# Finer batches for the expert-row gather: two rows per batch, a separate diagonal ring, a prefetch lead of two batches and a rescaled pacing table

A Trainium2 kernel in raw Bass, reviewed for correctness before it was run.

## The reference

~~~python
import math
import jax, jax.numpy as jnp
from jax import lax
import numpy as np
D_MODEL = 1024
BATCH = 1
SEQ = 512
DEPTH = 2
CHUNK = 64
RMS_EPS = 1e-6
SSM_GROUP = 16
SSM_WIDTH = D_MODEL // 4
SSM_GROUPS = SSM_WIDTH // SSM_GROUP
SSM_STATE = 64
GMLP_HEADS = 4
GMLP_HEAD_DIM = 64
GMLP_WIDTH = GMLP_HEADS * GMLP_HEAD_DIM
GMLP_BLOCK = 128
ATT_HEADS = 8
ATT_HEAD_DIM = 64
ATT_WIDTH = ATT_HEADS * ATT_HEAD_DIM
KV_RANK = 128
IDX_HEADS = 4
IDX_DIM = 64
TOPK_MAX = 256
Q_BLOCK = 128
MIX_WIDTH = SSM_WIDTH + GMLP_WIDTH + ATT_WIDTH
IN_SIZES = (SSM_WIDTH, GMLP_WIDTH, GMLP_WIDTH, ATT_WIDTH, KV_RANK, IDX_HEADS * IDX_DIM, IDX_DIM, IDX_HEADS)
IN_WIDTH = sum(IN_SIZES)
IN_SPLITS = [sum(IN_SIZES[:i + 1]) for i in range(len(IN_SIZES) - 1)]
PEER_HEADS = 8
PEER_KEY_DIM = 128
PEER_N_KEYS = 128
PEER_N_EXPERTS = PEER_N_KEYS * PEER_N_KEYS
PEER_TOPK = 16
PEER_TOKEN_BLOCK = 128
kernel_name = "hybrid_s5_gmlp_dsa_peer_adaln"
def rms_norm(x, g):
    xf = x.astype(jnp.float32)
    y = xf * lax.rsqrt(jnp.mean(xf * xf, axis=-1, keepdims=True) + RMS_EPS)
    return (y * g.astype(jnp.float32)).astype(x.dtype)
def ssm_mixer(u, a_re_log, a_im, b_re, b_im, c_re, c_im, d_skip, log_dt, w_glu, b_glu):
    f32 = jnp.float32
    Bsz, L, _ = u.shape
    uf = u.astype(f32)
    ug = uf.reshape(Bsz, L, SSM_GROUPS, SSM_GROUP)
    lam_re = -jnp.exp(a_re_log.astype(f32))
    lam_im = a_im.astype(f32)
    dt = jnp.exp(log_dt.astype(f32))[:, None]
    mag = jnp.exp(lam_re * dt)
    abar_re = mag * jnp.cos(lam_im * dt)
    abar_im = mag * jnp.sin(lam_im * dt)
    den = lam_re * lam_re + lam_im * lam_im
    p = abar_re - 1.0
    q = abar_im
    f_re = (p * lam_re + q * lam_im) / den
    f_im = (q * lam_re - p * lam_im) / den
    br = b_re.astype(f32)
    bi = b_im.astype(f32)
    bb_re = f_re[..., None] * br - f_im[..., None] * bi
    bb_im = f_re[..., None] * bi + f_im[..., None] * br
    bu_re = jnp.einsum('gph,blgh->blgp', bb_re, ug)
    bu_im = jnp.einsum('gph,blgh->blgp', bb_im, ug)
    a_re_t = jnp.broadcast_to(abar_re, bu_re.shape)
    a_im_t = jnp.broadcast_to(abar_im, bu_re.shape)
    def combine(left, right):
        a1r, a1i, b1r, b1i = left
        a2r, a2i, b2r, b2i = right
        return (a1r * a2r - a1i * a2i,
                a1r * a2i + a1i * a2r,
                a2r * b1r - a2i * b1i + b2r,
                a2r * b1i + a2i * b1r + b2i)
    _, _, s_re, s_im = lax.associative_scan(combine, (a_re_t, a_im_t, bu_re, bu_im), axis=1)
    y = (jnp.einsum('ghp,blgp->blgh', c_re.astype(f32), s_re)
         - jnp.einsum('ghp,blgp->blgh', c_im.astype(f32), s_im))
    y = y.reshape(Bsz, L, SSM_WIDTH) + d_skip.astype(f32) * uf
    yg = jax.nn.gelu(y)
    out = yg * jax.nn.sigmoid(yg @ w_glu.astype(f32) + b_glu.astype(f32))
    return out.astype(u.dtype)
def gmlp_mixer(u, v, w_sp, b_sp):
    Bsz, L, _ = u.shape
    nb = L // GMLP_BLOCK
    vf = v.reshape(Bsz, nb, GMLP_BLOCK, GMLP_HEADS, GMLP_HEAD_DIM).astype(jnp.float32)
    mu = jnp.mean(vf, axis=-1, keepdims=True)
    var = jnp.mean(jnp.square(vf - mu), axis=-1, keepdims=True)
    vn = ((vf - mu) * lax.rsqrt(var + RMS_EPS)).astype(v.dtype)
    chunk_id = jnp.arange(GMLP_BLOCK) // CHUNK
    mask = chunk_id[:, None] >= chunk_id[None, :]
    w = jnp.where(mask[None], w_sp, 0.0)
    mixed = jnp.einsum('hts,bnshd->bnthd', w, vn) + b_sp.T[None, None, :, :, None]
    out = u.reshape(Bsz, nb, GMLP_BLOCK, GMLP_HEADS, GMLP_HEAD_DIM) * mixed
    return out.reshape(Bsz, L, GMLP_WIDTH)
def dsa_mixer(q, c_kv, q_idx, k_idx, w_idx, w_uk, w_uv):
    f32 = jnp.float32
    Bsz, L = q.shape[0], q.shape[1]
    topk = min(TOPK_MAX, L // 4)
    nqb = L // Q_BLOCK
    slopes = jnp.exp2(-8.0 * (jnp.arange(ATT_HEADS, dtype=f32) + 1.0) / ATT_HEADS)
    q_abs = jnp.einsum('blhd,hdr->blhr', q, w_uk) * (ATT_HEAD_DIM ** -0.5)
    w_scaled = w_idx * (IDX_HEADS ** -0.5)
    key_chunk = jnp.arange(L) // CHUNK
    b_ix = jnp.arange(Bsz)[:, None, None]
    def to_blocks(a):
        return jnp.moveaxis(a.reshape((Bsz, nqb, Q_BLOCK) + a.shape[2:]), 1, 0)
    def block_fn(args):
        qa, qi, wi, qpos = args
        s = jnp.einsum('bthd,bsd->bths', qi, k_idx) * (IDX_DIM ** -0.5)
        score = jnp.einsum('bth,bths->bts', wi, jax.nn.relu(s)).astype(f32)
        adm = key_chunk[None, :] <= (qpos // CHUNK)[:, None]
        score = jnp.where(adm[None], score, -jnp.inf)
        sel_score, sel = lax.top_k(score, topk)
        valid = jnp.isfinite(sel_score)
        kv = c_kv[b_ix, sel]
        logits = jnp.einsum('bthr,btkr->bthk', qa, kv).astype(f32)
        dist = jnp.abs(qpos[None, :, None] - sel).astype(f32)
        logits = logits - slopes[None, None, :, None] * dist[:, :, None, :]
        logits = jnp.where(valid[:, :, None, :], logits, -jnp.inf)
        probs = jax.nn.softmax(logits, axis=-1).astype(kv.dtype)
        return jnp.einsum('bthk,btkr->bthr', probs, kv)
    qpos_blocks = jnp.arange(L).reshape(nqb, Q_BLOCK)
    o = lax.map(block_fn, (to_blocks(q_abs), to_blocks(q_idx), to_blocks(w_scaled), qpos_blocks))
    o = jnp.moveaxis(o, 0, 1).reshape(Bsz, L, ATT_HEADS, KV_RANK)
    out = jnp.einsum('blhr,hrd->blhd', o, w_uv)
    return out.reshape(Bsz, L, ATT_WIDTH)
def peer_ffn(h, w_q, sub_k1, sub_k2, peer_u, peer_v):
    f32 = jnp.float32
    Bsz, L, D = h.shape
    half = PEER_KEY_DIM // 2
    q = (h @ w_q).reshape(Bsz, L, PEER_HEADS, 2, half)
    s1 = jnp.einsum('blhd,nd->blhn', q[..., 0, :], sub_k1).astype(f32)
    s2 = jnp.einsum('blhd,nd->blhn', q[..., 1, :], sub_k2).astype(f32)
    v1, i1 = lax.top_k(s1, PEER_TOPK)
    v2, i2 = lax.top_k(s2, PEER_TOPK)
    ncand = PEER_TOPK * PEER_TOPK
    cand = (v1[..., :, None] + v2[..., None, :]).reshape(Bsz, L, PEER_HEADS, ncand)
    cand_idx = (i1[..., :, None] * PEER_N_KEYS + i2[..., None, :]).reshape(Bsz, L, PEER_HEADS, ncand)
    top_s, pos = lax.top_k(cand, PEER_TOPK)
    experts = jnp.take_along_axis(cand_idx, pos, axis=-1)
    gates = jax.nn.softmax(top_s, axis=-1).astype(h.dtype)
    n_tok = Bsz * L
    nb = n_tok // PEER_TOKEN_BLOCK
    hk = PEER_HEADS * PEER_TOPK
    hb = h.reshape(nb, PEER_TOKEN_BLOCK, D)
    eb = experts.reshape(nb, PEER_TOKEN_BLOCK, hk)
    gb = gates.reshape(nb, PEER_TOKEN_BLOCK, hk)
    def block_fn(args):
        hx, e, g = args
        act = jax.nn.gelu(jnp.einsum('tkd,td->tk', peer_u[e], hx))
        return jnp.einsum('tk,tkd->td', g * act, peer_v[e])
    out = lax.map(block_fn, (hb, eb, gb))
    return out.reshape(Bsz, L, D)
def setup_inputs(seed: int = 0) -> dict:
    key = jax.random.key(seed)
    ks = iter(jax.random.split(key, 40))
    D = D_MODEL
    NL = DEPTH
    def nrm(shape, scale):
        return jax.random.normal(next(ks), shape, jnp.float32) * scale
    x = nrm((BATCH, SEQ, D), 1.0)
    c = nrm((BATCH, D), 1.0)
    norm1_g = 1.0 + nrm((NL, D), 0.02)
    norm2_g = 1.0 + nrm((NL, D), 0.02)
    w_mod = nrm((NL, D, 6 * D), 0.5 * D ** -0.5)
    b_mod = nrm((NL, 6 * D), 0.02)
    w_in = nrm((NL, D, IN_WIDTH), D ** -0.5)
    ssm_a_re_log = math.log(0.5) + nrm((NL, SSM_GROUPS, SSM_STATE), 0.01)
    ssm_a_im = math.pi * jnp.arange(SSM_STATE, dtype=jnp.float32)[None, None, :] + nrm((NL, SSM_GROUPS, SSM_STATE), 0.01)
    ssm_b_re = nrm((NL, SSM_GROUPS, SSM_STATE, SSM_GROUP), (2 * SSM_GROUP) ** -0.5)
    ssm_b_im = nrm((NL, SSM_GROUPS, SSM_STATE, SSM_GROUP), (2 * SSM_GROUP) ** -0.5)
    ssm_c_re = nrm((NL, SSM_GROUPS, SSM_GROUP, SSM_STATE), 2.0 * SSM_STATE ** -0.5)
    ssm_c_im = nrm((NL, SSM_GROUPS, SSM_GROUP, SSM_STATE), 2.0 * SSM_STATE ** -0.5)
    ssm_d = nrm((NL, SSM_WIDTH), 0.5)
    ssm_log_dt = jax.random.uniform(next(ks), (NL, SSM_GROUPS), jnp.float32, math.log(1e-3), math.log(1e-1))
    ssm_w_glu = nrm((NL, SSM_WIDTH, SSM_WIDTH), SSM_WIDTH ** -0.5)
    ssm_b_glu = nrm((NL, SSM_WIDTH), 0.02)
    gmlp_w_sp = nrm((NL, GMLP_HEADS, GMLP_BLOCK, GMLP_BLOCK), 0.05)
    gmlp_b_sp = 1.0 + nrm((NL, GMLP_HEADS, GMLP_BLOCK), 0.02)
    kv_norm_g = 1.0 + nrm((NL, KV_RANK), 0.02)
    w_uk = nrm((NL, ATT_HEADS, ATT_HEAD_DIM, KV_RANK), KV_RANK ** -0.5)
    w_uv = nrm((NL, ATT_HEADS, KV_RANK, ATT_HEAD_DIM), KV_RANK ** -0.5)
    w_out = nrm((NL, MIX_WIDTH, D), MIX_WIDTH ** -0.5)
    peer_w_q = nrm((NL, D, PEER_HEADS * PEER_KEY_DIM), D ** -0.5)
    peer_k1 = nrm((NL, PEER_N_KEYS, PEER_KEY_DIM // 2), (PEER_KEY_DIM // 2) ** -0.5)
    peer_k2 = nrm((NL, PEER_N_KEYS, PEER_KEY_DIM // 2), (PEER_KEY_DIM // 2) ** -0.5)
    peer_u = nrm((NL, PEER_N_EXPERTS, D), D ** -0.5)
    peer_v = nrm((NL, PEER_N_EXPERTS, D), 0.3)
    final_g = 1.0 + nrm((D,), 0.02)
    return {"x": x, "c": c, "norm1_g": norm1_g, "norm2_g": norm2_g, "w_mod": w_mod, "b_mod": b_mod,
            "w_in": w_in, "ssm_a_re_log": ssm_a_re_log, "ssm_a_im": ssm_a_im, "ssm_b_re": ssm_b_re,
            "ssm_b_im": ssm_b_im, "ssm_c_re": ssm_c_re, "ssm_c_im": ssm_c_im, "ssm_d": ssm_d,
            "ssm_log_dt": ssm_log_dt, "ssm_w_glu": ssm_w_glu, "ssm_b_glu": ssm_b_glu,
            "gmlp_w_sp": gmlp_w_sp, "gmlp_b_sp": gmlp_b_sp, "kv_norm_g": kv_norm_g, "w_uk": w_uk,
            "w_uv": w_uv, "w_out": w_out, "peer_w_q": peer_w_q, "peer_k1": peer_k1, "peer_k2": peer_k2,
            "peer_u": peer_u, "peer_v": peer_v, "final_g": final_g}
def reference(x, c, norm1_g, norm2_g, w_mod, b_mod, w_in, ssm_a_re_log, ssm_a_im, ssm_b_re, ssm_b_im,
              ssm_c_re, ssm_c_im, ssm_d, ssm_log_dt, ssm_w_glu, ssm_b_glu, gmlp_w_sp, gmlp_b_sp,
              kv_norm_g, w_uk, w_uv, w_out, peer_w_q, peer_k1, peer_k2, peer_u, peer_v, final_g):
    Bsz, L, _ = x.shape
    c_act = jax.nn.silu(c)
    for l in range(DEPTH):
        mod = c_act @ w_mod[l] + b_mod[l]
        sh1, sc1, g1, sh2, sc2, g2 = jnp.split(mod[:, None, :], 6, axis=-1)
        h = rms_norm(x, norm1_g[l]) * (1.0 + sc1) + sh1
        proj = h @ w_in[l]
        u_a, u_b, v_b, q, ckv, qi, ki, wi = jnp.split(proj, IN_SPLITS, axis=-1)
        y_a = ssm_mixer(u_a, ssm_a_re_log[l], ssm_a_im[l], ssm_b_re[l], ssm_b_im[l], ssm_c_re[l],
                        ssm_c_im[l], ssm_d[l], ssm_log_dt[l], ssm_w_glu[l], ssm_b_glu[l])
        y_b = gmlp_mixer(u_b, v_b, gmlp_w_sp[l], gmlp_b_sp[l])
        y_c = dsa_mixer(q.reshape(Bsz, L, ATT_HEADS, ATT_HEAD_DIM), rms_norm(ckv, kv_norm_g[l]),
                        qi.reshape(Bsz, L, IDX_HEADS, IDX_DIM), ki, wi, w_uk[l], w_uv[l])
        mix = jnp.concatenate([y_a, y_b, y_c], axis=-1)
        x = x + g1 * (mix @ w_out[l])
        h = rms_norm(x, norm2_g[l]) * (1.0 + sc2) + sh2
        x = x + g2 * peer_ffn(h, peer_w_q[l], peer_k1[l], peer_k2[l], peer_u[l], peer_v[l])
    return rms_norm(x, final_g)
_drawn_inputs = setup_inputs
def setup_inputs(seed=0):
    import zlib
    import numpy as np
    out = dict(_drawn_inputs(seed))
    spreads = {}
    factors = {'norm2_g': 4.541,
     'ssm_a_re_log': 64.0,
     'ssm_a_im': 3.188,
     'ssm_b_re': 3.951,
     'ssm_b_im': 4.426,
     'ssm_c_re': 11.869,
     'ssm_c_im': 10.66,
     'ssm_log_dt': 3.597,
     'ssm_w_glu': 5.136,
     'ssm_b_glu': 24.69,
     'gmlp_b_sp': 7.116,
     'kv_norm_g': 7.329,
     'final_g': 19.527}
    for name, (base, spread) in spreads.items():
        noise = np.random.default_rng([zlib.crc32(name.encode()), seed]).standard_normal(out[name].shape)
        drawn = base * np.exp(spread * noise) if base else spread * noise
        out[name] = __import__('jax').numpy.asarray(drawn.astype(out[name].dtype))
    for name, factor in factors.items():
        out[name] = (out[name] * factor).astype(out[name].dtype)
    return out
~~~

## The kernel before

This version passed the check below.

Parts that the change does not touch are left out, as marked.

~~~python
import math
from contextlib import ExitStack
import concourse.bass as bass
from concourse import mybir
F32 = mybir.dt.float32
I32 = mybir.dt.int32
U32 = mybir.dt.uint32
ALU = mybir.AluOpType
ACT = mybir.ActivationFunctionType
AXX = mybir.AxisListType.X
D = 1024
T = 128
SEQ = 512
NB = SEQ // T
DEPTH = 2
KT = D // 128
EPS = 1e-6
IN_W = 1732
AH, AHD, RANK = 8, 64, 128
IH = 4
TOPK = 128
PH, PK, NKEY = 8, 16, 128
HK = PH * PK
NEXP = NKEY * NKEY
NR = 8
GB = 4
NBAT = HK // GB
AHEAD = NR // GB
NEG = -1e30
GONE = -3e38
GELU_A, GELU_S = 0.044715, math.sqrt(2.0 / math.pi)
C_V, C_Q, C_CKV, C_QI, C_KI, C_WI = 512, 768, 1280, 1408, 1664, 1728
GROUPS = [(0, 512), (512, 512), (1024, 512), (1536, IN_W - 1536)]
SHIFT1, SCALE1, GATE1, SHIFT2, SCALE2, GATE2 = range(6)
PACE = {
    "start": [3], "projected": [4, 5, 6, 7], "states": [8], "gated": [9],
    "picked": [10 + (r + 1) * 6 // 16 for r in range(16)],
    "heads": [16 + (3 * h + 1) // 4 for h in range(8)],
    "values": [22], "x1": [23], "h2": [25], "queries": [25],
    "routing": [26, 27, 28, 28, 29, 30],
}
def upto(stage, i=0):
    return PACE[stage][i]
NAMES = """x_in ss1 h_ready hT_ps hT_sb proj_ps proj_sb ki_cached bu_ps bu_used prods y_ps glu_in glu_th
yg_ready z_ps z_th vn_ready ckvn_ready g_ps mix_ready ckvT_ps ckv_cached sc_ps relu_sb qa_ps qa_sb
lg_ps lg_used nmax exp_done p_ready pt_ps pt_sb o_ps o_sb yc_ps yc_sb out_ps x1_ready ss2 h2_ready
h2T_ps h2T_sb pq_ps pq_sb s_ps top_ready gexp routed chain act_pre act_th w_ready diag_ready dots
mixed xn_ready x_stored x1_loaded x1_saved cc_exp crep_ready e_ready e_ps mod_ps mod_added params c_loaded w_l0 w_l1
gain_in state_re debug""".split()
def build(nc, A, out, debug=None):
    ctx = ExitStack()
    with ctx:
        def sb(name, cols, dt=F32, rows=128):
            return ctx.enter_context(nc.sbuf_tensor(name, [rows, cols], dt))
        def ps(name, cols):
            return ctx.enter_context(nc.psum_tensor(name, [128, cols], F32))
        ringU = [sb(f"ringU{i}", D) for i in range(NR)]
        ringV = [sb(f"ringV{i}", D) for i in range(NR)]
        wring = [sb(f"wring{i}", KT * 512) for i in range(2)]
        modb = sb("modb", 6 * D)
        wk = sb("wk", 4 * D)
        xs, hh, hT = sb("xs", D), sb("hh", D), sb("hT", D)
        mixT = sb("mixT", D)
        pr = sb("pr", 3 * 512 + 260)
        h2g, g2g = sb("h2g", D), sb("g2g", D)
        cosT, sinT = sb("cosT", D), sb("sinT", D)
        BBre, BBim = sb("BBre", 256), sb("BBim", 256)
        CCre, nCre, nCim = sb("CCre", 256), sb("nCre", 256), sb("nCim", 256)
        wglu, wuk, wuv, wsT = sb("wglu", 512), sb("wuk", 512), sb("wuv", 512), sb("wsT", 512)
        kT, kvg, bsp = sb("kT", 128), sb("kvg", 128), sb("bsp", 512, rows=1)
        ckv_all, ckvT_all, kiT_all = sb("ckv_all", 512), sb("ckvT_all", 512), sb("kiT_all", 512)
        nd0 = sb("nd0", 512)
        ident = sb("ident", 128)
        diag = sb("diag", GB * 128)
        ones = sb("ones", 64, rows=1)
        gate_w, gate_g = sb("gate_w", HK), sb("gate_g", HK)
        idx_w, idx_g = sb("idx_w", HK, U32), sb("idx_g", HK, U32)
        val, vix = sb("val", 256), sb("vix", 256, U32)
        cv, cpos = sb("cv", HK), sb("cpos", HK, U32)
        m8 = sb("m8", 8)
        sm = pr[:, 0:40 * 8]
        iota16 = sb("iota16", 16)
        cols = sb("cols", 64)
        it = sb("it", 16, I32)
        state = sb("state", 16)
        abat, atmp = sb("abat", 2 * GB), sb("atmp", 2 * GB)
        wbat = sb("wbat", 2 * GB)
        py = ps("py", D)
        pj = [ps("pj0", 512), ps("pj1", 512)]
        pw = ps("pw", 4 * 512)
        x_mid = nc.dram_tensor("x_mid", [SEQ, D], F32, kind="Internal").ap()
        x_mix = nc.dram_tensor("x_mix", [SEQ, D], F32, kind="Internal").ap()
        ux = A["peer_u"].rearrange("l e d -> (l e) d")
        vx = A["peer_v"].rearrange("l e d -> (l e) d")
        def col(i, n=1):
            return cols[:, i:i + n]
        SS1, RS1, SS2, RS2, B128, LIMP, PCOL, HALF, ODD = range(9)
        V5, R5, MU, DEN, NM, RD, WSC, DSK, BGH, CACT, EVEN = 9, 14, 19, 23, 31, 39, 47, 51, 53, 55, 63
        S = {n: ctx.enter_context(nc.semaphore(n)) for n in NAMES}
        nums = sorted(s.num for s in S.values())
        assert nums == list(range(nums[0], nums[0] + len(nums)))
        arrive = ctx.enter_context(nc.semaphore("arrive"))
        go = {e: ctx.enter_context(nc.semaphore("go_" + e)) for e in ("pool", "act", "pe", "dve")}
        landU = [ctx.enter_context(nc.semaphore(f"landU{i}")) for i in range(NR)]
        landV = [ctx.enter_context(nc.semaphore(f"landV{i}")) for i in range(NR)]
        consts = ctx.enter_context(nc.semaphore("consts"))
        LAND = 16 * HK // NR
        NPAR = 35
# ... lines 109 to 126 left out
        def is_first(b):
            return isinstance(b, int) and b == 0
        @block.gpsimd
        def _(pool):
            pool.memset(ident[:, :], 0.0).then_inc(consts, 1)
            pool.memset(ones[:, :], 1.0).then_inc(consts, 1)
            pool.memset(ckv_all[:, :], 0.0).then_inc(consts, 1)
            pool.memset(ckvT_all[:, :], 0.0).then_inc(consts, 1)
            pool.memset(kiT_all[:, :], 0.0).then_inc(consts, 1)
            pool.iota(wk[:, 0:512].bitcast(I32), pattern=[[1, 512]], base=0, channel_multiplier=-1).then_inc(consts, 1)
            pool.iota(it[:, 0:1], pattern=[[0, 1]], base=0, channel_multiplier=1).then_inc(consts, 1)
            pool.iota(wk[:, 512:528].bitcast(I32), pattern=[[1, 16]], base=0, channel_multiplier=0).then_inc(consts, 1)
            pool.wait_ge(consts, 8)
            pool.affine_select(out=ident[:, :], in_=ident[:, :], compare_op=ALU.not_equal, fill=1.0,
                               base=0, pattern=[[-1, 128]], channel_multiplier=1).then_inc(consts, 1)
            def leg(l, b, mixers, g, before):
                def rows(ring, land, src, j, freed, idx):
                    for k in range(j * GB, (j + 1) * GB):
                        if k >= NR and g is not None:
                            pool.wait_ge(freed, k - NR + 1)
                        pool.indirect_dma_start(
                            out=ring[k % NR][:, :], out_offset=None, in_=src,
                            in_offset=bass.IndirectOffsetOnAxis(ap=idx[:, k % HK:k % HK + 1], axis=0),
                        ).then_inc(land[k % NR], 16)
                if g is not None:
                    rows(ringU, landU, ux, AHEAD, S["dots"], idx_g)
                    for j in range(AHEAD, NBAT):
                        if j + 1 < NBAT:
                            rows(ringU, landU, ux, j + 1, S["dots"], idx_g)
                        rows(ringV, landV, vx, j, S["mixed"], idx_g)
                if mixers:
                    pool.wait_ge(S["routed"], 1)
                    for j in range(NBAT, NBAT + AHEAD):
                        rows(ringU, landU, ux, j, S["dots"], idx_w)
                    for j in range(NBAT, NBAT + AHEAD):
                        rows(ringV, landV, vx, j, S["mixed"], idx_w)
                meet(pool, "pool")
            legs(pool, leg)
        @block.scalar
        def _(a):
            def leg(l, b, mixers, g, before):
                done = [0]
                def gathered(n):
                    if g is None:
                        return
                    while done[0] < n:
                        j = done[0]
                        if j < NBAT:
                            a.wait_ge(S["act_pre"], j + 1)
                            a.activation(atmp[:, (j % 2) * GB:(j % 2 + 1) * GB], atmp[:, (j % 2) * GB:(j % 2 + 1) * GB],
                                         ACT.Tanh, scale=GELU_S).then_inc(S["act_th"], 1)
                        if j >= 1:
                            a.wait_ge(S["w_ready"], j)
                            for k in range((j - 1) * GB, j * GB):
                                if k >= GB:
                                    a.wait_ge(S["mixed"], k - GB + 1)
                                a.activation(diag[:, (k % GB) * 128:(k % GB + 1) * 128], ident[:, :], ACT.Copy,
                                             scale=wbat[:, k % (2 * GB):k % (2 * GB) + 1]).then_inc(S["diag_ready"], 1)
                        done[0] += 1
                def copy(dst, src, sem):
                    a.activation(dst, src, ACT.Copy).then_inc(S[sem], 1)
                if mixers:
                    if is_first(b):
                        a.wait_ge(S["c_loaded"], 16)
                        a.activation(cols[:, EVEN - 8:EVEN], sm[:, 312:320], ACT.Exp, scale=-1.0).then_inc(S["cc_exp"], 1)
                    a.wait_ge(S["x_in"], 16)
                    if is_first(b):
                        gathered(2)
                        a.wait_ge(S["mod_added"], 24)
                    a.activation(hh[:, :], xs[:, :], ACT.Square, accum_out=col(SS1)).then_inc(S["ss1"], 1)
                    gathered(upto("start"))
                    for n in range(2):
                        a.wait_ge(S["hT_ps"], n + 1)
                        copy(hT[:, n * 512:(n + 1) * 512], pj[n][:, :], "hT_sb")
                    for n in range(4):
                        a.wait_ge(S["proj_ps"], n + 1)
                        wide = 512 if n < 3 else 260
                        copy(pr[:, n * 512:n * 512 + wide], pj[n % 2][:, 0:wide], "proj_sb")
                        if n < 3:
                            gathered(upto("projected", n))
                    copy(kiT_all[:, bass.ds(b * T, T)], pj[1][:, 128:256], "ki_cached")
                    gathered(upto("states"))
                    a.wait_ge(S["ckvT_ps"], 1)
                    copy(ckvT_all[:, bass.ds(b * T, T)], pj[1][:, 256:384], "ckv_cached")
                    copy(ckv_all[:, bass.ds(b * T, T)], wk[:, 1664:1792], "ckv_cached")
                    a.wait_ge(S["glu_in"], 1)
                    a.activation(wk[:, 256:512], wk[:, 256:512], ACT.Tanh, scale=GELU_S).then_inc(S["glu_th"], 1)
                    gathered(upto("gated"))
                    a.wait_ge(S["z_ps"], 1)
                    for j in range(2):
                        a.activation(wk[:, 512 + j * 128:640 + j * 128], pj[0][:, 256 + j * 128:384 + j * 128], ACT.Tanh,
                                     scale=0.5, bias=col(BGH + j)).then_inc(S["z_th"], 1)
                    for h in range(IH):
# ... lines 220 to 222 left out
                    for n in range(2):
                        a.wait_ge(S["qa_ps"], n + 1)
                        a.activation(hh[:, n * 512:(n + 1) * 512], pj[n][:, :], ACT.Copy,
                                     scale=AHD ** -0.5).then_inc(S["qa_sb"], 1)
                    gathered(upto("picked", 15))
                    def evac_p(h):
                        a.wait_ge(S["pt_ps"], h + 1)
# ... lines 230 to 237 left out
                    for h in range(AH):
# ... lines 239 to 243 left out
                        if h >= 1:
                            evac_p(h - 1)
                        gathered(upto("heads", h))
                    evac_p(AH - 1)
                    a.wait_ge(S["yc_ps"], 1)
                    copy(mixT[:, 512:1024], pw[:, 1536:2048], "yc_sb")
                    gathered(upto("values"))
                    a.wait_ge(S["x1_ready"], 2)
                    gathered(upto("x1"))
                    a.activation(wk[:, 1024:2048], xs[:, :], ACT.Square, accum_out=col(SS2)).then_inc(S["ss2"], 1)
                    gathered(upto("h2"))
                    for n in range(2):
                        a.wait_ge(S["h2T_ps"], n + 1)
                        copy(hT[:, n * 512:(n + 1) * 512], pj[n][:, :], "h2T_sb")
                    for n in range(2):
                        a.wait_ge(S["pq_ps"], n + 1)
                        copy(pr[:, n * 512:(n + 1) * 512], pj[n][:, :], "pq_sb")
                        if n == 0:
                            gathered(upto("queries"))
                    gathered(upto("routing", 4))
                    a.wait_ge(S["top_ready"], 1)
                    a.activation(gate_w[:, :], gate_w[:, :], ACT.Exp).then_inc(S["gexp"], 1)
                gathered(NBAT + 1)
                meet(a, "act")
            legs(a, leg)
        @block.tensor
        def _(t):
            t.wait_ge(consts, 9)
            def leg(l, b, mixers, g, before):
                done = [0]
                def gathered(n):
                    if g is None:
                        return
                    while done[0] < n:
                        j = done[0]
                        if j >= 1:
                            for k in range((j - 1) * GB, j * GB):
                                t.wait_ge(S["diag_ready"], k + 1)
                                t.wait_ge(landV[k % NR], before + 16 * (k // NR + 1))
                                for c in range(2):
                                    mm = t.matmul(py[:, c * 512:(c + 1) * 512], diag[:, (k % GB) * 128:(k % GB + 1) * 128],
                                                  ringV[k % NR][:, c * 512:(c + 1) * 512], start=k == 0, stop=k == HK - 1)
                                mm.then_inc(S["mixed"], 1)
                        done[0] += 1
                def turn(dst, src, last=None):
                    m = t.transpose(dst, src, ident[:, :])
                    if last:
                        m.then_inc(S[last], 1)
                wn = [0]
                def weights():
                    n = wn[0]
                    wn[0] += 1
                    t.wait_ge(S[f"w_l{n % 2}"], 16 * (n // 2 + 1))
                    return wring[n % 2]
                if mixers:
                    if is_first(b):
                        t.wait_ge(S["e_ready"], 1)
                        for i in range(2):
                            turn(pw[:, i * 128:(i + 1) * 128], wk[:, 512 + i * 128:640 + i * 128])
                            turn(pw[:, 256 + i * 128:384 + i * 128], wk[:, 768 + i * 128:896 + i * 128])
                            turn(pw[:, 512 + i * 128:640 + i * 128], wk[:, 1280 + i * 128:1408 + i * 128])
                            turn(pw[:, 768 + i * 128:896 + i * 128], wk[:, 1536 + i * 128:1664 + i * 128])
                        for h in range(4):
                            turn(pw[:, 1024 + h * 128:1152 + h * 128], wk[:, 2048 + h * 128:2176 + h * 128])
                        turn(pw[:, 1536:1664], wk[:, 1792:1920], "e_ps")
                        t.wait_ge(S["crep_ready"], 1)
                        for n in range(12):
                            wt = weights()
                            if n >= 2:
                                t.wait_ge(S["mod_added"], n - 1)
                            for k in range(KT):
                                mm = t.matmul(pj[n % 2][:, :], mixT[:, k * 128:(k + 1) * 128], wt[:, k * 512:(k + 1) * 512],
                                              start=k == 0, stop=k == KT - 1)
                            mm.then_inc(S["mod_ps"], 1)
                            gathered(n // 4)
                    gathered(2)
                    t.wait_ge(S["h_ready"], 1)
                    for k in range(KT):
                        turn(pj[k // 4][:, (k % 4) * 128:(k % 4 + 1) * 128], hh[:, k * 128:(k + 1) * 128],
                             "hT_ps" if k % 4 == 3 else None)
                    t.wait_ge(S["hT_sb"], 2)
                    def across(dst, wt, gc, c0, width, last=None):
                        for k in range(KT):
                            mm = t.matmul(dst, wt[:, k * gc + c0:k * gc + c0 + width], hT[:, k * 128:(k + 1) * 128],
                                          start=k == 0, stop=k == KT - 1)
                        return mm
                    def along(dst, wt, gc, c0, width):
                        for k in range(KT):
                            mm = t.matmul(dst, hT[:, k * 128:(k + 1) * 128], wt[:, k * gc + c0:k * gc + c0 + width],
                                          start=k == 0, stop=k == KT - 1)
                        return mm
                    wt = weights()
                    for f in range(4):
                        mm = across(pj[0][:, f * 128:(f + 1) * 128], wt, 512, f * 128, 128)
                    mm.then_inc(S["proj_ps"], 1)
                    gathered(upto("projected", 0) - 1)
                    wt = weights()
                    along(pj[1][:, 0:256], wt, 512, 0, 256)
                    for f in range(2):
                        mm = across(pj[1][:, 256 + f * 128:384 + f * 128], wt, 512, 256 + f * 128, 128)
                    mm.then_inc(S["proj_ps"], 1)
# ... lines 345 to 351 left out
                    mm.then_inc(S["bu_ps"], 1)
                    gathered(upto("projected", 1) - 1)
                    wt = weights()
                    for f in range(2):
                        across(pj[0][:, f * 128:(f + 1) * 128], wt, 512, f * 128, 128)
                    along(pj[0][:, 256:384], wt, 512, 256, 128)
                    across(pj[0][:, 384:512], wt, 512, 384, 128).then_inc(S["proj_ps"], 1)
                    gathered(upto("projected", 2) - 1)
                    wt = weights()
                    gc = GROUPS[3][1]
# ... lines 362 to 365 left out
                    along(pj[1][:, 256:260], wt, gc, 192, 4).then_inc(S["proj_ps"], 1)
                    gathered(upto("projected", 3) - 1)
                    t.wait_ge(S["prods"], 1)
                    t.wait_ge(S["proj_sb"], 3)
# ... lines 370 to 376 left out
                    mm.then_inc(S["y_ps"], 1)
                    gathered(upto("states") - 1)
                    t.wait_ge(S["vn_ready"], 1)
                    t.wait_ge(S["ki_cached"], 1)
# ... lines 381 to 387 left out
                    turn(pj[1][:, 256:384], wk[:, 1664:1792], "ckvT_ps")
                    gathered(upto("gated") - 1)
                    t.wait_ge(S["yg_ready"], 1)
                    for jo in range(2):
# ... lines 392 to 404 left out
                    for n in range(2):
# ... lines 406 to 409 left out
                        mm.then_inc(S["qa_ps"], 1)
                    gathered(upto("picked", 15) - 1)
                    t.wait_ge(S["relu_sb"], 4)
                    t.wait_ge(S["qa_sb"], 2)
                    def logits(h):
# ... lines 415 to 417 left out
                        t.matmul(pw[:, (h % 2) * 512:(h % 2 + 1) * 512], q, ckvT_all[:, :],
                                 start=True, stop=True).then_inc(S["lg_ps"], 1)
                    def values(h):
                        t.wait_ge(S["p_ready"], h + 1)
                        if h >= 2:
# ... lines 423 to 433 left out
                    for h in range(AH):
                        logits(h)
                        if h >= 1:
                            values(h - 1)
                        gathered(upto("heads", h) - 1)
                    values(AH - 1)
                    t.wait_ge(S["o_sb"], 2)
                    for h in range(AH):
                        mm = t.matmul(pw[64 * (h % 2):64 * (h % 2) + 64, 1536 + (h // 2) * 128:1664 + (h // 2) * 128],
                                      wuv[:, h * 64:(h + 1) * 64], pr[:, h * 128:(h + 1) * 128], start=True, stop=True)
                    mm.then_inc(S["yc_ps"], 1)
                    gathered(upto("values") - 1)
                    t.wait_ge(S["yc_sb"], 1)
                    for n in range(2):
# ... lines 448 to 451 left out
                        mm.then_inc(S["out_ps"], 1)
                    gathered(upto("h2") - 1)
                    t.wait_ge(S["h2_ready"], 1)
                    for k in range(KT):
# ... lines 456 to 458 left out
                    for n in range(2):
# ... lines 460 to 463 left out
                        if n == 0:
                            gathered(upto("queries") - 1)
                    t.wait_ge(S["pq_sb"], 2)
                    for half in range(2):
# ... lines 468 to 470 left out
                    mm.then_inc(S["s_ps"], 1)
                    gathered(upto("routing", 4) - 1)
                gathered(NBAT + 1)
                meet(t, "pe")
            legs(t, leg)
        @block.vector
        def _(v):
# ... lines 478 to 488 left out
            def leg(l, b, mixers, g, before):
# ... lines 490 to 499 left out
                def weigh(j):
                    v.wait_ge(S["act_th"], j + 1)
                    s = slice((j % 2) * GB, (j % 2 + 1) * GB)
                    link(v.scalar_tensor_tensor(wbat[:, s], atmp[:, s], 1.0, abat[:, s], ALU.add, ALU.mult))
                    v.tensor_tensor(wbat[:, s], wbat[:, s], gate_g[:, j * GB:(j + 1) * GB], ALU.mult).then_inc(S["w_ready"], 1)
                def gathered(n):
                    if g is None:
                        return
                    while done[0] < n:
                        j = done[0]
                        if j < NBAT:
                            s = slice((j % 2) * GB, (j % 2 + 1) * GB)
                            for k in range(j * GB, (j + 1) * GB):
                                v.wait_ge(landU[k % NR], before + 16 * (k // NR + 1))
                                c = k % (2 * GB)
                                v.tensor_tensor_reduce(out=ringU[k % NR][:, :], in0=ringU[k % NR][:, :], in1=h2g[:, :],
                                                       scale=1.0, scalar=0.0, op0=ALU.mult, op1=ALU.add,
                                                       accum_out=abat[:, c:c + 1]).then_inc(S["dots"], 1)
                            v.wait_ge(S["dots"], (j + 1) * GB)
                            link(v.tensor_tensor(atmp[:, s], abat[:, s], abat[:, s], ALU.mult))
                            link(v.tensor_scalar(atmp[:, s], atmp[:, s], GELU_A, 1.0, ALU.mult, ALU.add))
                            v.tensor_tensor(atmp[:, s], atmp[:, s], abat[:, s], ALU.mult).then_inc(S["act_pre"], 1)
                        if j >= 1:
                            if j >= 3:
                                v.wait_ge(S["diag_ready"], (j - 2) * GB)
                            weigh(j - 1)
                        done[0] += 1
# ... lines 527 to 553 left out
                def parameters():
# ... lines 555 to 654 left out
                        for gg in range(2):
                            lo = 64 * gg
                            note(v.tensor_copy(e5[lo:lo + 64, :, :, gg, :], s5[lo:lo + 64]))
                    for at, to in ((1024, 1280), (1152, 1536)):
                        for gg, msk in ((0, EVEN), (1, ODD)):
                            c4 = wk[:, to:to + 256].rearrange("p (j g n) -> p j g n", j=2, g=2)[:, :, gg, :]
                            s4 = wk[:, at:at + 128].rearrange("p (j n) -> p j n", j=2)
                            note(v.tensor_scalar(c4, s4, col(msk), None, ALU.mult))
                    settled()
                    v.tensor_copy(m8[:, :], mag).then_inc(S["e_ready"], 1)
                    v.wait_ge(S["e_ps"], 1)
                    note(v.tensor_copy(BBre[:, :], pw[:, 0:256]))
                    note(v.tensor_copy(BBim[:, :], pw[:, 256:512]))
                    note(v.tensor_copy(CCre[:, :], pw[:, 512:768]))
                    note(v.tensor_scalar(nCre[:, :], pw[:, 512:768], -1.0, None, ALU.mult))
                    note(v.tensor_scalar(nCim[:, :], pw[:, 768:1024], -1.0, None, ALU.mult))
                    note(v.tensor_copy(wsT[:, :], pw[:, 1024:1536]))
                    note(v.tensor_copy(kT[:, :], pw[:, 1536:1664]))
                    settled()
                    link(v.memset(wsT[64:128, :].rearrange("p (h t) -> p h t", h=4)[:, :, 0:64], 0.0))
                    link(v.tensor_scalar(cols[:, BGH:BGH + 2], cols[:, BGH:BGH + 2], 0.5, None, ALU.mult))
                    link(v.memset(state[:, :], 0.0))
                    link(v.memset(col(B128), 0.0))
                    link(v.tensor_scalar(col(LIMP), col(HALF), 64.0, 64.0, ALU.mult, ALU.add))
                    link(v.tensor_tensor(col(LIMP), col(LIMP), col(PCOL), ALU.subtract))
                    gathered(1)
                    for n in range(12):
                        v.wait_ge(S["mod_ps"], n + 1)
                        v.tensor_tensor(modb[:, n * 512:(n + 1) * 512], modb[:, n * 512:(n + 1) * 512], pj[n % 2][:, :],
                                        ALU.add).then_inc(S["mod_added"], 1)
                        gathered(n // 4)
                    v.wait_ge(S["mod_added"], 12)
                    for i, gain in ((SCALE1, hh), (SCALE2, hT)):
                        m = modb[:, i * D:(i + 1) * D]
                        v.scalar_tensor_tensor(m, m, 1.0, gain[:, :], ALU.add, ALU.mult).then_inc(S["mod_added"], 6)
                    v.wait_ge(S["mod_added"], 24)
                def mod(i, c0=0, n=D):
                    return modb[:, i * D + c0:i * D + c0 + n]
                def normed(ss, rs, scale, shift, ready):
                    link(v.tensor_scalar(col(ss), col(ss), 1.0 / D, EPS, ALU.mult, ALU.add))
                    rsqrt(col(rs), col(ss), it[:, 2:3])
                    link(v.scalar_tensor_tensor(hh[:, :], xs[:, :], col(rs), mod(scale), ALU.mult, ALU.mult))
                    v.tensor_tensor(hh[:, :], hh[:, :], mod(shift), ALU.add).then_inc(S[ready], 1)
                def mixer():
                    if is_first(b):
                        parameters()
                    else:
                        link(v.tensor_scalar(col(B128), col(B128), 128.0, None, ALU.add))
                        link(v.tensor_scalar(col(LIMP), col(LIMP), 128.0, None, ALU.add))
                    gathered(1)
                    v.wait_ge(S["ss1"], 1)
                    normed(SS1, RS1, SCALE1, SHIFT1, "h_ready")
                    gathered(upto("projected", 1))
                    v.wait_ge(S["bu_ps"], 1)
                    pq = pw[:, :].rearrange("p (q r x) -> p q r x", q=4, r=2)
                    bre, bim = pq[:, :, 0, :], pq[:, :, 1, :]
                    def q4(x):
                        return x.rearrange("p (q x) -> p q x", q=4)
                    t1, t2, t3, t4 = (wk[:, i * D:(i + 1) * D] for i in range(4))
                    cosq, sinq = q4(cosT[:, :]), q4(sinT[:, :])
                    note(v.tensor_tensor(q4(t1), bre, cosq, ALU.mult))
                    note(v.tensor_tensor(q4(t2), bim, sinq, ALU.mult))
                    note(v.tensor_tensor(q4(t3), bim, cosq, ALU.mult))
                    settled()
                    v.tensor_tensor(q4(t4), bre, sinq, ALU.mult).then_inc(S["bu_used"], 1)
                    note(v.tensor_tensor(t1, t1, t2, ALU.add))
                    v.wait_ge(S["bu_used"], 1)
                    link(v.tensor_tensor(t3, t3, t4, ALU.subtract))
                    gathered(upto("projected", 2))
                    for m in range(8):
                        ms = slice(m * 128, (m + 1) * 128)
                        mg = m8[:, m:m + 1].broadcast_to([128, 128])
                        note(v.tensor_tensor_scan(t2[:, ms], mg, t1[:, ms], state[:, m:m + 1], ALU.mult, ALU.add))
                        note(v.tensor_tensor_scan(t4[:, ms], mg, t3[:, ms], state[:, 8 + m:9 + m], ALU.mult, ALU.add))
                    settled()
                    gathered(upto("projected", 3))
                    note(v.tensor_tensor(t1, t2, cosT[:, :], ALU.mult))
                    note(v.tensor_tensor(t3, t4, sinT[:, :], ALU.mult))
# ... lines 733 to 758 left out
                    v.scalar_tensor_tensor(wk[:, 1664:1792], ckv, col(R5 + 4), kvg[:, :], ALU.mult, ALU.mult).then_inc(S["ckvn_ready"], 1)
                    gathered(upto("states"))
                    v.wait_ge(S["g_ps"], 1)
                    v.tensor_tensor(mixT[:, 256:512], pj[1][:, 0:256], pr[:, 256:512], ALU.mult).then_inc(S["mix_ready"], 1)
# ... lines 763 to 772 left out
                    v.tensor_scalar(y, y, 0.5, None, ALU.mult).then_inc(S["yg_ready"], 1)
                    gathered(upto("gated"))
                    v.wait_ge(S["z_th"], 2)
                    link(v.scalar_tensor_tensor(yt, wk[:, 512:768], 1.0, y, ALU.add, ALU.mult))
# ... lines 777 to 790 left out
                    link(v.tensor_tensor(nd, am, nd, ALU.add))
                    gathered(upto("gated") + 1)
                    for r in range(TOPK // 8):
                        link(v.max(val[:, 0:8], sc))
                        link(v.match_replace(sc, val[:, 0:8], sc, GONE))
                        gathered(upto("picked", r))
                    link(v.tensor_scalar(D_, sc, -2e38, NEG, ALU.is_gt, ALU.mult))
                    link(v.tensor_tensor(D_, D_, nd, ALU.add))
                    def scale_p(h):
                        v.wait_ge(S["exp_done"], h + 1)
                        link(v.reciprocal(col(RD + h), col(DEN + h)))
                        P = wk[:, 3072 + (h % 2) * 512:3584 + (h % 2) * 512]
                        v.tensor_scalar(P, P, col(RD + h), None, ALU.mult).then_inc(S["p_ready"], 1)
                    for h in range(AH):
# ... lines 805 to 807 left out
                        L = wk[:, 2048 + (h % 2) * 512:2560 + (h % 2) * 512]
# ... lines 809 to 812 left out
                        if h >= 1:
                            scale_p(h - 1)
                        gathered(upto("heads", h))
                    scale_p(AH - 1)
                    gathered(upto("values"))
                    for n in range(2):
                        v.wait_ge(S["out_ps"], n + 1)
# ... lines 820 to 822 left out
                    v.wait_ge(S["x1_ready"], 2)
                    gathered(upto("x1"))
                    v.wait_ge(S["ss2"], 1)
                    normed(SS2, RS2, SCALE2, SHIFT2, "h2_ready")
                    gathered(upto("h2"))
                    v.wait_ge(S["s_ps"], 1)
                    s16 = pw[:, :].rearrange("p (f n) -> p f n", f=16)
# ... lines 830 to 835 left out
                    for f in range(16):
                        note(v.max_index(i16[:, f, 0:8], v16[:, f, 0:8], s16[:, f, :]))
                        note(v.match_replace(r16[:, f, :], v16[:, f, 0:8], s16[:, f, :], GONE))
                        if f % 8 == 7:
                            gathered(upto("routing", f // 8))
                    settled()
                    for f in range(16):
# ... lines 843 to 846 left out
                    settled()
                    gathered(upto("routing", 2))
                    cand = wk[:, 0:2048].rearrange("p (h a b) -> p h a b", h=8, a=16)
                    va = val[:, 0:128].unsqueeze(2).broadcast_to([128, 128, 16]).rearrange("p (h a) b -> p h a b", h=8)
# ... lines 851 to 864 left out
                    settled()
                    gathered(upto("routing", 3))
                    for h in range(PH):
                        note(v.max(cv8[:, h, 8:16], d8[:, h, :]))
# ... lines 869 to 871 left out
                    settled()
                    gathered(upto("routing", 4))
                    gw8 = gate_w[:, :].rearrange("p (h k) -> p h k", h=8)
                    v.tensor_tensor(gw8, cv8, cv8[:, :, 0:1].broadcast_to([128, 8, 16]), ALU.subtract).then_inc(S["top_ready"], 1)
# ... lines 876 to 888 left out
                    for src, half, dst in ((af, 0, e1), (bf, 1, e2)):
# ... lines 890 to 893 left out
                        link(v.tensor_reduce(dst, eq, AXX, ALU.add))
                        gathered(upto("routing", 5))
                    link(v.tensor_scalar(e1, e1, float(NKEY), float(l * NEXP), ALU.mult, ALU.add))
                    link(v.tensor_tensor(e1, e1, e2, ALU.add))
# ... lines 898 to 904 left out
                if mixers:
                    mixer()
                gathered(NBAT + 1)
                if g is not None:
                    v.wait_ge(S["mixed"], HK)
                    v.wait_ge(S["x1_loaded"], 16)
                    link(v.tensor_tensor(wk[:, 0:D], py[:, :], g2g[:, :], ALU.mult))
                    if g[0] < DEPTH - 1:
                        v.tensor_tensor(wk[:, D:2 * D], wk[:, 0:D], wk[:, 3 * D:4 * D], ALU.add).then_inc(S["xn_ready"], 1)
# ... lines 914 to 923 left out
                if mixers:
                    note(v.tensor_copy(h2g[:, :], hh[:, :]))
                    note(v.tensor_copy(g2g[:, :], mod(GATE2)))
                    note(v.tensor_copy(gate_g[:, :], gate_w[:, :]))
                    note(v.tensor_copy(idx_g[:, :], idx_w[:, :]))
                meet(v, "dve")
            legs(v, leg)
        @block.sync
        def _(sp):
# ... lines 933 to 935 left out
            def leg(l, b, mixers, g, before):
# ... lines 937 to 1020 left out
                sp.sem_clear(range(nums[0], nums[-1] + 1))
                for s in go.values():
                    sp.sem_inc(s, 1)
            legs(sp, leg)
_INS = ["x", "c", "norm1_g", "norm2_g", "w_mod", "b_mod", "w_in", "ssm_a_re_log", "ssm_a_im", "ssm_b_re",
# ... lines 1026 to 1028 left out
DEBUG = None
def kernel(**inputs):
# ... lines 1031 to 1035 left out
    for name in _INS:
        a = np.ascontiguousarray(inputs[name])
        arrays[f"in_{name}"] = a
        A[name] = nc.dram_tensor(f"in_{name}", a.shape, mybir.dt.from_np(a.dtype), kind="ExternalInput").ap()
    out = nc.dram_tensor("out", (1, SEQ, D), F32, kind="ExternalOutput").ap()
# ... lines 1041 to 1044 left out
~~~

## The change

The gather of expert rows is cut into batches of two rows instead of four, so that dots, GELU, diagonals and mixing matmuls interleave more finely with the mixer stages. The diagonal ring keeps four slots through its own constant `ND`. The U prefetch keeps its four-row lead over V through `LEAD`. `PACE` and the fixed `gathered(...)` calls are rescaled to 64 batches, and more of them are placed under the modulation matmuls of a layer's first block.

~~~diff
--- before.py
+++ after.py
@@ -22,23 +22,25 @@
 PH, PK, NKEY = 8, 16, 128
 HK = PH * PK
 NEXP = NKEY * NKEY
 NR = 8
-GB = 4
+GB = 2
 NBAT = HK // GB
 AHEAD = NR // GB
+LEAD = 2
+ND = 4
 NEG = -1e30
 GONE = -3e38
 GELU_A, GELU_S = 0.044715, math.sqrt(2.0 / math.pi)
 C_V, C_Q, C_CKV, C_QI, C_KI, C_WI = 512, 768, 1280, 1408, 1664, 1728
 GROUPS = [(0, 512), (512, 512), (1024, 512), (1536, IN_W - 1536)]
 SHIFT1, SCALE1, GATE1, SHIFT2, SCALE2, GATE2 = range(6)
 PACE = {
-    "start": [3], "projected": [4, 5, 6, 7], "states": [8], "gated": [9],
-    "picked": [10 + (r + 1) * 6 // 16 for r in range(16)],
-    "heads": [16 + (3 * h + 1) // 4 for h in range(8)],
-    "values": [22], "x1": [23], "h2": [25], "queries": [25],
-    "routing": [26, 27, 28, 28, 29, 30],
+    "start": [3], "projected": [8, 10, 12, 14], "states": [16], "gated": [18],
+    "picked": [20 + (r + 1) * 3 // 4 for r in range(16)],
+    "heads": [32 + (h + 1) * 3 // 2 for h in range(8)],
+    "values": [45], "x1": [47], "h2": [50], "queries": [50],
+    "routing": [52, 54, 56, 57, 59, 61],
 }
 def upto(stage, i=0):
     return PACE[stage][i]
 NAMES = """x_in ss1 h_ready hT_ps hT_sb proj_ps proj_sb ki_cached bu_ps bu_used prods y_ps glu_in glu_th
@@ -70,9 +72,9 @@
         kT, kvg, bsp = sb("kT", 128), sb("kvg", 128), sb("bsp", 512, rows=1)
         ckv_all, ckvT_all, kiT_all = sb("ckv_all", 512), sb("ckvT_all", 512), sb("kiT_all", 512)
         nd0 = sb("nd0", 512)
         ident = sb("ident", 128)
-        diag = sb("diag", GB * 128)
+        diag = sb("diag", ND * 128)
         ones = sb("ones", 64, rows=1)
         gate_w, gate_g = sb("gate_w", HK), sb("gate_g", HK)
         idx_w, idx_g = sb("idx_w", HK, U32), sb("idx_g", HK, U32)
         val, vix = sb("val", 256), sb("vix", 256, U32)
@@ -148,12 +150,13 @@
                             out=ring[k % NR][:, :], out_offset=None, in_=src,
                             in_offset=bass.IndirectOffsetOnAxis(ap=idx[:, k % HK:k % HK + 1], axis=0),
                         ).then_inc(land[k % NR], 16)
                 if g is not None:
-                    rows(ringU, landU, ux, AHEAD, S["dots"], idx_g)
+                    for j in range(AHEAD, AHEAD + LEAD):
+                        rows(ringU, landU, ux, j, S["dots"], idx_g)
                     for j in range(AHEAD, NBAT):
-                        if j + 1 < NBAT:
-                            rows(ringU, landU, ux, j + 1, S["dots"], idx_g)
+                        if j + LEAD < NBAT:
+                            rows(ringU, landU, ux, j + LEAD, S["dots"], idx_g)
                         rows(ringV, landV, vx, j, S["mixed"], idx_g)
                 if mixers:
                     pool.wait_ge(S["routed"], 1)
                     for j in range(NBAT, NBAT + AHEAD):
@@ -177,11 +180,11 @@
                                          ACT.Tanh, scale=GELU_S).then_inc(S["act_th"], 1)
                         if j >= 1:
                             a.wait_ge(S["w_ready"], j)
                             for k in range((j - 1) * GB, j * GB):
-                                if k >= GB:
-                                    a.wait_ge(S["mixed"], k - GB + 1)
-                                a.activation(diag[:, (k % GB) * 128:(k % GB + 1) * 128], ident[:, :], ACT.Copy,
+                                if k >= ND:
+                                    a.wait_ge(S["mixed"], k - ND + 1)
+                                a.activation(diag[:, (k % ND) * 128:(k % ND + 1) * 128], ident[:, :], ACT.Copy,
                                              scale=wbat[:, k % (2 * GB):k % (2 * GB) + 1]).then_inc(S["diag_ready"], 1)
                         done[0] += 1
                 def copy(dst, src, sem):
                     a.activation(dst, src, ACT.Copy).then_inc(S[sem], 1)
@@ -190,9 +193,9 @@
                         a.wait_ge(S["c_loaded"], 16)
                         a.activation(cols[:, EVEN - 8:EVEN], sm[:, 312:320], ACT.Exp, scale=-1.0).then_inc(S["cc_exp"], 1)
                     a.wait_ge(S["x_in"], 16)
                     if is_first(b):
-                        gathered(2)
+                        gathered(5)
                         a.wait_ge(S["mod_added"], 24)
                     a.activation(hh[:, :], xs[:, :], ACT.Square, accum_out=col(SS1)).then_inc(S["ss1"], 1)
                     gathered(upto("start"))
                     for n in range(2):
@@ -280,9 +283,9 @@
                             for k in range((j - 1) * GB, j * GB):
                                 t.wait_ge(S["diag_ready"], k + 1)
                                 t.wait_ge(landV[k % NR], before + 16 * (k // NR + 1))
                                 for c in range(2):
-                                    mm = t.matmul(py[:, c * 512:(c + 1) * 512], diag[:, (k % GB) * 128:(k % GB + 1) * 128],
+                                    mm = t.matmul(py[:, c * 512:(c + 1) * 512], diag[:, (k % ND) * 128:(k % ND + 1) * 128],
                                                   ringV[k % NR][:, c * 512:(c + 1) * 512], start=k == 0, stop=k == HK - 1)
                                 mm.then_inc(S["mixed"], 1)
                         done[0] += 1
                 def turn(dst, src, last=None):
@@ -314,10 +317,10 @@
                             for k in range(KT):
                                 mm = t.matmul(pj[n % 2][:, :], mixT[:, k * 128:(k + 1) * 128], wt[:, k * 512:(k + 1) * 512],
                                               start=k == 0, stop=k == KT - 1)
                             mm.then_inc(S["mod_ps"], 1)
-                            gathered(n // 4)
-                    gathered(2)
+                            gathered(n // 2)
+                    gathered(1)
                     t.wait_ge(S["h_ready"], 1)
                     for k in range(KT):
                         turn(pj[k // 4][:, (k % 4) * 128:(k % 4 + 1) * 128], hh[:, k * 128:(k + 1) * 128],
                              "hT_ps" if k % 4 == 3 else None)
@@ -676,14 +679,14 @@
                     link(v.memset(state[:, :], 0.0))
                     link(v.memset(col(B128), 0.0))
                     link(v.tensor_scalar(col(LIMP), col(HALF), 64.0, 64.0, ALU.mult, ALU.add))
                     link(v.tensor_tensor(col(LIMP), col(LIMP), col(PCOL), ALU.subtract))
-                    gathered(1)
+                    gathered(0)
                     for n in range(12):
                         v.wait_ge(S["mod_ps"], n + 1)
                         v.tensor_tensor(modb[:, n * 512:(n + 1) * 512], modb[:, n * 512:(n + 1) * 512], pj[n % 2][:, :],
                                         ALU.add).then_inc(S["mod_added"], 1)
-                        gathered(n // 4)
+                        gathered(n // 2)
                     v.wait_ge(S["mod_added"], 12)
                     for i, gain in ((SCALE1, hh), (SCALE2, hT)):
                         m = modb[:, i * D:(i + 1) * D]
                         v.scalar_tensor_tensor(m, m, 1.0, gain[:, :], ALU.add, ALU.mult).then_inc(S["mod_added"], 6)
@@ -700,9 +703,9 @@
                         parameters()
                     else:
                         link(v.tensor_scalar(col(B128), col(B128), 128.0, None, ALU.add))
                         link(v.tensor_scalar(col(LIMP), col(LIMP), 128.0, None, ALU.add))
-                    gathered(1)
+                    gathered(2)
                     v.wait_ge(S["ss1"], 1)
                     normed(SS1, RS1, SCALE1, SHIFT1, "h_ready")
                     gathered(upto("projected", 1))
                     v.wait_ge(S["bu_ps"], 1)
~~~

## The check

The check is the build for the chip, then a run in the instruction-level simulator with its race detector on. The run must end, and the outputs must be finite and agree with the reference within bounds. The ways it can end:

A. it passes
B. a data race: two accesses to the same memory (SBUF, PSUM or DRAM) that nothing orders, a PSUM bank conflict among them
C. a semaphore race: a wait that different increments can meet, or an increment or clear that is not ordered with a wait and can change what the wait sees
D. deadlock or hang: instructions wait on each other for ever, whether the build finds the cycle, the simulator stops, or the run times out
E. NaN or inf turns up in an output or on the way
F. wrong values: finite, but they differ from the reference by more than the check allows
G. a read of memory that was never written or still holds another tile's data, or an access out of bounds
H. the build refuses the kernel: no space, an operand or instruction that the hardware rules do not allow, or a check of the builder such as low-precision accumulation
I. the chip stops the program with an error

## The review, before the run

With `GB = 2` the constants are `NBAT = 64`, `AHEAD = 4`, `LEAD = 2` and `ND = 4`. The main risk is a cycle between engines, because each engine runs its gather steps at fixed places among mixer waits.

**Needs of one step j.**
- DVE step j needs tanh j-1 (ACT step j-1), diagonals of batch j-3 (`(j - 2) * GB`), and U(j).
- ACT step j needs DVE step j, and through `k - ND + 1` the mixing of batch j-3, which is PE step j-2.
- PE step j needs ACT step j and V(j-1).
- Pool issues U4, U5, U6, V4, U7, V5 and so on. U(j) follows V(j-3), which needs batch j-7 mixed. V(j-1) follows U(j+1), which needs the dots of batch j-3. Both look far enough back.

**Ordinary leg, start.**
- DVE does steps 0 and 1, with ACT step 0 supplying `act_th`, then `h_ready`.
- ACT step 2 waits for DVE step 2, which comes after `h_ready`. PE's `gathered(1)` does nothing, so nothing blocks the transposes.
- ACT step 3 needs batch 0 mixed. PE does that in `gathered(7)` after `proj_ps` 1, from prefetched rows.

**Two-step segments.** DVE's second step now needs ACT inside the same segment.
- 10: ACT step 8 follows `proj_ps` 2, which needs nothing later from DVE.
- 12 and 14: ACT steps 10 and 12 follow `proj_ps` 3 and 4.
- 16: ACT step 14 needs DVE step 14. ACT step 15 needs PE step 13, which follows `prods`, already signalled.
- 18: ACT step 16 follows `glu_in`, signalled before DVE waits on `glu_th`.
- 19 to 32: ACT step 18 follows `qa_sb`, as in the old placement.
- Heads: targets are 33, 35, 36, 38, 39, 41, 42, 44. In each iteration exp, `scale_p` and `evac_p` precede the gather calls.
- 47: ACT step 45 follows `x1_ready`. ACT step 46 needs PE step 44, which follows `out_ps`.
- 50: PE step 47 needs ACT step 47, after `ss2`. DVE supplies it after issuing `h2_ready`.
- 59 and 61: ACT reaches 59 before `top_ready`. DVE step 60 needs ACT step 59, after `gexp`.

**First block of layer 1.** PE and DVE both run `gathered(n // 2)`. PE increments `mod_ps` and DVE adds before gathering. At n=4, PE step 1 needs ACT step 1 and DVE step 1, both reachable. At n=10, PE step 4 uses prefetched V batch 3, and DVE step 4 uses U4, freed at two dots. ACT's `gathered(5)` finishes before its wait on `mod_added` 24. This needs `x_in` by n=4 rather than n=8. The issuing code is not shown, but it is unlikely to sit between those points.

**Buffers.**
- `diag`: slot k%4 is rewritten after `mixed >= k-3`, so the reader of k-4 is done. Its size stays 512 columns.
- `wbat`: column k%4 equals `(j % 2) * GB` plus the row. `weigh(j-1)` waits until batch j-3's diagonals are built.
- `abat`, `atmp`: two halves of two columns. `weigh`'s reading op is linked before the half is reused.
- `ringU`, `ringV`: refilled only after `dots` or `mixed` reaches k-7. Each slot still lands 16 times per leg, so `LAND` and `before` hold.
- The prefetch for the next leg is still rows 0 to 7, since 4 batches times 2 rows is 8.
- `py`: start at k=0, stop at k=127, order unchanged. DVE reads it only after `mixed` reaches 128.

**Counts.** `w_ready`, `act_pre` and `act_th` reach 64, while `dots`, `diag_ready` and `mixed` reach 128. Step 64 finishes batch 63 on all three engines, and the U guard `j + LEAD < NBAT` stops at batch 63.

**Mixer races.** The very first leg runs with `g is None`, so mixer ordering never rested on the gather waits. Numerics are unchanged: same dots, same GELU, same accumulation order.

**Least trust:** the pacing around `prods`, `glu_in` and the first block's modulation loop, where a one-step error would stop every engine. The traced numbers close.

A 92%, B 2%, C 1%, D 4%, E 0%, F 1%, G 0%, H 0%, I 0%.

Forecast: A.

## The result

The version passed the check.

## An earlier try

An earlier version of this change deadlocked:

~~~text
DeadlockException: Deadlock detected!
simulate(): machine quiescent with 8 timeline(s) still parked — deadlock:
  core 0 I-11669: parked on SemWait { wait: SyncWait { sync_type: semaphore, id: 154, ant_name: Some("diag_ready"), wait_mode: sem_ge_imm, wait_value: Some(6), wait_reg: None }, receive_overhead_ns: 11 }
  core 0 I-147: parked on SemWait { wait: SyncWait { sync_type: semaphore, id: 156, ant_name: Some("mixed"), wait_mode: sem_ge_imm, wait_value: Some(1), wait_reg: None }, receive_overhead_ns: 8 }
  core 0 I-17631: parked on SemWait { wait: SyncWait { sync_type: semaphore, id: 105, ant_name: Some("proj_ps"), wait_mode: sem_ge_imm, wait_value: Some(1), wait_reg: None }, receive_overhead_ns: 0 }
  core 0 I-4306: parked on SemWait { wait: SyncWait { sync_type: semaphore, id: 156, ant_name: Some("mixed"), wait_mode: sem_ge_imm, wait_value: Some(1), wait_reg: None }, receive_overhead_ns: 8 }
  core 0 I-4308: parked on DeviceAcquire { device: Engine { engine: Activation, component: WAIT_STAGE }, role: OTHER, parts: DeviceParts { mask: 65535, mode: 0 } }
[cut]
~~~

From that version to this one:

~~~diff
--- before.py
+++ after.py
@@ -29,19 +29,19 @@
 LEAD = 2
 ND = 4
 NEG = -1e30
 GONE = -3e38
 GELU_A, GELU_S = 0.044715, math.sqrt(2.0 / math.pi)
 C_V, C_Q, C_CKV, C_QI, C_KI, C_WI = 512, 768, 1280, 1408, 1664, 1728
 GROUPS = [(0, 512), (512, 512), (1024, 512), (1536, IN_W - 1536)]
 SHIFT1, SCALE1, GATE1, SHIFT2, SCALE2, GATE2 = range(6)
 PACE = {
-    "start": [6], "projected": [8, 10, 12, 14], "states": [16], "gated": [18],
+    "start": [3], "projected": [8, 10, 12, 14], "states": [16], "gated": [18],
     "picked": [20 + (r + 1) * 3 // 4 for r in range(16)],
     "heads": [32 + (h + 1) * 3 // 2 for h in range(8)],
     "values": [45], "x1": [47], "h2": [50], "queries": [50],
     "routing": [52, 54, 56, 57, 59, 61],
 }
 def upto(stage, i=0):
     return PACE[stage][i]
 NAMES = """x_in ss1 h_ready hT_ps hT_sb proj_ps proj_sb ki_cached bu_ps bu_used prods y_ps glu_in glu_th
 yg_ready z_ps z_th vn_ready ckvn_ready g_ps mix_ready ckvT_ps ckv_cached sc_ps relu_sb qa_ps qa_sb
@@ -188,19 +188,19 @@
                         done[0] += 1
                 def copy(dst, src, sem):
                     a.activation(dst, src, ACT.Copy).then_inc(S[sem], 1)
                 if mixers:
                     if is_first(b):
                         a.wait_ge(S["c_loaded"], 16)
                         a.activation(cols[:, EVEN - 8:EVEN], sm[:, 312:320], ACT.Exp, scale=-1.0).then_inc(S["cc_exp"], 1)
                     a.wait_ge(S["x_in"], 16)
                     if is_first(b):
-                        gathered(2)
+                        gathered(5)
                         a.wait_ge(S["mod_added"], 24)
                     a.activation(hh[:, :], xs[:, :], ACT.Square, accum_out=col(SS1)).then_inc(S["ss1"], 1)
                     gathered(upto("start"))
                     for n in range(2):
                         a.wait_ge(S["hT_ps"], n + 1)
                         copy(hT[:, n * 512:(n + 1) * 512], pj[n][:, :], "hT_sb")
                     for n in range(4):
                         a.wait_ge(S["proj_ps"], n + 1)
                         wide = 512 if n < 3 else 260
~~~

## Which parts matter

Each of these was run through the same check:

- the change without its part at lines 36 to 74 (from `"start": [3], "projected": [4, 5, 6, 7], "states": [8], "gated": [9],`) of the kernel before: was refused by the build ("IndexError: slice (Some(256), Some(384), None) for dimension 1 is out of range [0, 256] for [128, 256] /   line 271, in _: legs(a, leg) /   line 123, in legs: leg(0, b, True, (0, b - 1), (b - 1) * LAND)")
- the change without its part at lines 152 to 183 (from `rows(ringU, landU, ux, AHEAD, S["dots"], idx_g)`) of the kernel before: deadlocked ("DeadlockException: Deadlock detected! / simulate(): machine quiescent with 11 timeline(s) still parked — deadlock: /   core 0 I-11662: parked on SemWait { wait: SyncWait { sync_type: semaphore, id: 154, ant_name: Some("diag_ready"), wait_mode: sem_ge_imm, wait_value: Some(4), wait_reg: None }, receive_overhead_ns: 11 }")

## Why

**What the risk was.** The rings keep their depth in rows: 8 rows in each ring, 4 diagonals, 4 rows of U lead. The batch columns `abat`, `atmp` and `wbat` shrink from 8 to 4, still two halves. What moves is where each engine stops between mixer stages, so the danger is a cycle of waits. The tool texts printed are one build refusal and two deadlocks.

**Start of an ordinary leg.**
- PE code order: `gathered(1)`, which mixes nothing; the transposes; `t.wait_ge(S["hT_sb"], 2)`; the first projection group; then `gathered(upto("projected", 0) - 1)`, which first mixes batch 0.
- ACT code order: `gathered(upto("start"))`, then the `hT_sb` copies.
- So ACT must not need a mixed row inside `start`. With `"start": [3]` it runs steps 0 to 2 and builds rows 0 to 3, and `if k >= ND` is false for all of them.

**The earlier try had `"start": [6]`.** ACT step 3 builds row 4 and waits for `mixed` 1. That increment lies behind PE's wait on `hT_sb`, whose copies follow ACT's step 3. The printed waits fit:
- DVE step 5 waits for `diag_ready` 3 × 2 = 6.
- ACT waits for `mixed` 1.
- Pool waits for `mixed` 1 before V row 8, since `k - NR + 1` is 1.

PE's own wait is not among the printed lines. By the same trace, `[4]` would stick too (not run).

**Diagonal ring apart from batch size.** With lines 152 to 183 of the change left out, ACT keeps `if k >= GB` with `GB = 2`. Row 2, in step 2, then waits for `mixed` 1 inside `start`, and the same cycle closes. DVE stops at step 4, which needs `diag_ready` 2 × 2 = 4, the value printed. So `ND = 4` in ACT's guard is what lets `"start": [3]` finish.

**Ring width.** With lines 36 to 74 left out, `diag` has `GB * 128` = 256 columns, and row 2 asks for 256 to 384. The build refuses it. With `ND * 128` all four slots exist.

**First block of layer 1.** PE runs `gathered(n // 2)` inside the modulation loop. At n=6, step 2 needs `diag_ready` 3, which is ACT step 2. ACT's `gathered(5)` now stands before `a.wait_ge(S["mod_added"], 24)`. With `gathered(2)`, ACT step 2 would follow that wait, while DVE's adds need PE's later `mod_ps` (traced, not run alone). At n=10, ACT step 4 needs `mixed` 4, which PE gave at n=6, and DVE step 4, which follows `mod_ps` 11, raised before PE's own step 4.

**Reuse of slots.**
- `diag`: row k waits for `mixed` k - 3, so row k - 4 has been read. A bound one lower would let ACT overwrite a diagonal still in use (not run).
- `wbat`: `v.wait_ge(S["diag_ready"], (j - 2) * GB)` covers batch j - 3, the last user of the half that `weigh(j - 1)` writes.
- Rings: refills wait for `k - NR + 1`. Each slot lands 16 times per leg, which keeps `LAND` and `before` right.

**Not settled.**
- The left-out part at lines 152 to 183 holds Pool's lead, ACT's guard and ACT's slot index (`k % GB`, while PE reads `k % ND`). The printed value points to the guard; whether `LEAD = 2` is needed was not run alone.
- The old `PACE` with the wide ring was not run, because the build stopped first.
- The earlier try differs in two places, and its printed waits show only the first.
- The waiter on `proj_ps` 1 (I-17631) cannot be placed. The visible `proj_ps` wait is ACT's, and ACT was held earlier.
- No run shows whether the finer batches are faster.

## On a chip

The Trainium skill's VectorE page ("VectorE: DVE Perf Modes") warns that high-rate semaphore increments from one engine can deadlock another on trn2, and advises spacing dense completion increments from several engines. This change doubles the per-leg counts of `act_pre`, `act_th` and `w_ready` from 32 to 64, and nothing shown says whether that density matters on a chip. Speed on a chip is also open, on nothing shown.

## The review in hindsight

The forecast was right. The step that decided it was "ACT step 3 needs batch 0 mixed. PE does that in `gathered(7)` after `proj_ps` 1, from prefetched rows." It places the first mixed row behind the transposes and so shows why ACT may run only three steps in `start`.

Its least-trust line was incomplete. It named "the pacing around `prods`, `glu_in` and the first block's modulation loop". The modulation loop is indeed tight, since by trace ACT's old `gathered(2)` would stop it, but the line leaves out the ordinary leg's start, which has no step to spare. There `"start": [3]` is the deepest target that `ND = 4` and PE's `gathered(1)` allow. By trace, one more ACT step in `start`, or a two-row guard, closes a cycle, and both deadlocks shown fit that place.

The `x_in` timing in the first block was closed with "it is unlikely to sit between those points". That is a guess about lines left out above; the pass supports it, but the review could not have proved it.

## What to carry to other kernels

When a batch size changes, check every ring depth and guard that borrowed its constant, and separate those that should not follow it. Here the run that left the two-row guard on ACT (with Pool's old lead) deadlocked, and the two-row width left on `diag` was refused by the build.
For each pacing point, count the last step an engine runs before it hands over a mixer result. Check that this step needs nothing the receiving engine does only after that hand-over.
Rescale the pacing of all engines together, including the fixed counts outside the table, because a deeper target on ACT alone (`"start": [6]`) closes, by trace, the cycle that the earlier try's printed waits fit.
